# Two-layer stack of short convolution, sliding-window sink attention and SwiGLU

A Trainium2 kernel in Tile, and a series of changes to it. Each change is traced through the code, then its result is given.

Activations are held feature-major as eight [128, 512] tiles `hs`, and each fp32 product of a projection or of attention is three F32R matmuls over a high and a low part (`mm3`), accumulated in PSUM banks from `ps_mm`, `ps_sc` and `ps_pt`. Weights stream through `wraw` by DMA; ScalarE rounds the high part and VectorE subtracts to get the low part. A `Residual` object gathers sums of squares in `acc`, turns them into per-token factors through `token_rstd` and `token_rows` (one shared bank, `ps_sm`), and updates `hs` in two halves of 256 tokens, mostly while the next projection is already running. Data dependencies and slot reuse are tracked by the framework, while the blocks under `tc.manual_schedule` fix the order of the named engines' queues as written. Attention works by head pair, with its stages interleaved by the string `ORDER`.

## The reference

~~~python
import math
import jax, jax.numpy as jnp
from jax import lax
import numpy as np
D_MODEL = 1024
BATCH = 1
SEQ = 512
DEPTH = 2
N_A = DEPTH // 2
N_B = DEPTH - N_A
CONV_W = 3
HEAD_DIM = 64
N_HEADS = D_MODEL // HEAD_DIM
N_KV_HEADS = 4
GROUP = N_HEADS // N_KV_HEADS
WINDOW = 128
BLOCK = 128
ROT_DIM = HEAD_DIM // 4
ROPE_THETA = 500000.0
D_FF = ((8 * D_MODEL // 3 + 255) // 256) * 256
EPS = 1e-6
NEG = -1e30
kernel_name = "yoco_shortconv_swa_sink_hybrid"
def rmsnorm(x, g):
    xf = x.astype(jnp.float32)
    r = lax.rsqrt(jnp.mean(xf * xf, axis=-1, keepdims=True) + EPS)
    return (xf * r).astype(x.dtype) * g
def rope_tables(seq_len, dtype):
    inv_freq = ROPE_THETA ** (-jnp.arange(0, ROT_DIM, 2, dtype=jnp.float32) / ROT_DIM)
    ang = jnp.arange(seq_len, dtype=jnp.float32)[:, None] * inv_freq[None, :]
    return jnp.cos(ang)[:, None, :].astype(dtype), jnp.sin(ang)[:, None, :].astype(dtype)
def partial_rotary(t, cos, sin):
    half = ROT_DIM // 2
    t1, t2, rest = t[..., :half], t[..., half:ROT_DIM], t[..., ROT_DIM:]
    return jnp.concatenate([t1 * cos - t2 * sin, t2 * cos + t1 * sin, rest], axis=-1)
def causal_depthwise_conv3(u, w):
    s = u.shape[1]
    up = jnp.pad(u, ((0, 0), (CONV_W - 1, 0), (0, 0)))
    return up[:, 0:s] * w[0] + up[:, 1:s + 1] * w[1] + up[:, 2:s + 2] * w[2]
def short_conv_mixer(h, w_in, conv_w, w_out):
    bcx = h @ w_in
    b_gate, c_gate, u = jnp.split(bcx, 3, axis=-1)
    y = b_gate * causal_depthwise_conv3(c_gate * u, conv_w)
    return y @ w_out
def swiglu(h, w_gate_up, w_down):
    g, u = jnp.split(h @ w_gate_up, 2, axis=-1)
    return (jax.nn.silu(g) * u) @ w_down
def sliding_window_sink_attention(q, k, v, sinks):
    bsz, s = q.shape[0], q.shape[1]
    nb = s // BLOCK
    qb = q.reshape(bsz, nb, BLOCK, N_KV_HEADS, GROUP, HEAD_DIM)
    def with_prev(t):
        tb = t.reshape(bsz, nb, BLOCK, N_KV_HEADS, HEAD_DIM)
        prev = jnp.concatenate([jnp.zeros_like(tb[:, :1]), tb[:, :-1]], axis=1)
        return jnp.concatenate([prev, tb], axis=2)
    kk, vv = with_prev(k), with_prev(v)
    scale = 1.0 / math.sqrt(HEAD_DIM)
    scores = jnp.einsum('bnqhgd,bnkhd->bnhgqk', qb, kk).astype(jnp.float32) * scale
    qi = jnp.arange(BLOCK)[:, None]
    kj = jnp.arange(2 * BLOCK)[None, :]
    diff = BLOCK + qi - kj
    band = (diff >= 0) & (diff < WINDOW)
    not_pad = (jnp.arange(nb)[:, None, None] > 0) | (kj[None] >= BLOCK)
    valid = band[None] & not_pad
    scores = jnp.where(valid[None, :, None, None], scores, NEG)
    sink = jnp.broadcast_to(
        sinks.astype(jnp.float32).reshape(N_KV_HEADS, GROUP)[None, None, :, :, None, None],
        scores.shape[:-1] + (1,))
    probs = jax.nn.softmax(jnp.concatenate([scores, sink], axis=-1), axis=-1)[..., :-1]
    out = jnp.einsum('bnhgqk,bnkhd->bnqhgd', probs.astype(v.dtype), vv)
    return out.reshape(bsz, s, N_HEADS * HEAD_DIM)
def setup_inputs(seed: int = 0) -> dict:
    key = jax.random.key(seed)
    ks = jax.random.split(key, 24)
    f32 = jnp.float32
    D, F = D_MODEL, D_FF
    QD = N_HEADS * HEAD_DIM
    KVD = N_KV_HEADS * HEAD_DIM
    def nrm(k, shape, fan_in):
        return jax.random.normal(k, shape, f32) * (fan_in ** -0.5)
    def gain(k, shape):
        return 1.0 + 0.05 * jax.random.normal(k, shape, f32)
    return {
        "x": jax.random.normal(ks[0], (BATCH, SEQ, D), f32),
        "a_pre_norm": gain(ks[1], (N_A, D)),
        "a_w_in": nrm(ks[2], (N_A, D, 3 * D), D),
        "a_conv_w": nrm(ks[3], (N_A, CONV_W, D), CONV_W),
        "a_w_out": nrm(ks[4], (N_A, D, D), D),
        "a_post_norm": gain(ks[5], (N_A, D)),
        "ffn_pre_norm": gain(ks[6], (DEPTH, D)),
        "ffn_w_gate_up": nrm(ks[7], (DEPTH, D, 2 * F), D),
        "ffn_w_down": nrm(ks[8], (DEPTH, F, D), F),
        "ffn_post_norm": gain(ks[9], (DEPTH, D)),
        "kv_norm": gain(ks[10], (D,)),
        "w_kv": nrm(ks[11], (D, 2 * KVD), D),
        "b_pre_norm": gain(ks[12], (N_B, D)),
        "b_w_q": nrm(ks[13], (N_B, D, QD), D),
        "b_sinks": 0.5 * jax.random.normal(ks[14], (N_B, N_HEADS), f32),
        "b_w_o": nrm(ks[15], (N_B, QD, D), QD),
        "b_post_norm": gain(ks[16], (N_B, D)),
    }
def reference(x, a_pre_norm, a_w_in, a_conv_w, a_w_out, a_post_norm,
              ffn_pre_norm, ffn_w_gate_up, ffn_w_down, ffn_post_norm,
              kv_norm, w_kv,
              b_pre_norm, b_w_q, b_sinks, b_w_o, b_post_norm):
    bsz, s, _ = x.shape
    cos, sin = rope_tables(s, x.dtype)
    h = x
    for l in range(DEPTH):
        if l < N_A:
            mix = short_conv_mixer(rmsnorm(h, a_pre_norm[l]), a_w_in[l], a_conv_w[l], a_w_out[l])
            h = h + rmsnorm(mix, a_post_norm[l])
        else:
            j = l - N_A
            if j == 0:
                kv = rmsnorm(h, kv_norm) @ w_kv
                k_sh, v_sh = jnp.split(kv, 2, axis=-1)
                k_sh = partial_rotary(k_sh.reshape(bsz, s, N_KV_HEADS, HEAD_DIM), cos, sin)
                v_sh = v_sh.reshape(bsz, s, N_KV_HEADS, HEAD_DIM)
            q = (rmsnorm(h, b_pre_norm[j]) @ b_w_q[j]).reshape(bsz, s, N_HEADS, HEAD_DIM)
            q = partial_rotary(q, cos, sin)
            attn = sliding_window_sink_attention(q, k_sh, v_sh, b_sinks[j]) @ b_w_o[j]
            h = h + rmsnorm(attn, b_post_norm[j])
        ff = swiglu(rmsnorm(h, ffn_pre_norm[l]), ffn_w_gate_up[l], ffn_w_down[l])
        h = h + rmsnorm(ff, ffn_post_norm[l])
    return h
_drawn_inputs = setup_inputs
def setup_inputs(seed=0):
    import zlib
    import numpy as np
    out = dict(_drawn_inputs(seed))
    spreads = {}
    factors = {'b_sinks': 5.944}
    for name, (base, spread) in spreads.items():
        noise = np.random.default_rng([zlib.crc32(name.encode()), seed]).standard_normal(out[name].shape)
        drawn = base * np.exp(spread * noise) if base else spread * noise
        out[name] = __import__('jax').numpy.asarray(drawn.astype(out[name].dtype))
    for name, factor in factors.items():
        out[name] = (out[name] * factor).astype(out[name].dtype)
    return out
~~~

## The kernel

This version passes the check below.

~~~python
from contextlib import ExitStack
import numpy as np
import concourse.bass as bass
import concourse.tile as tile
from concourse import mybir
from concourse._compat import with_exitstack
from concourse.masks import make_identity
F32 = mybir.dt.float32
F32R = mybir.dt.float32r
AF = mybir.ActivationFunctionType
ALU = mybir.AluOpType
PSUM = bass.MemoryType.PSUM
P = 128
D = 1024
S = 512
KT = D // P
F = 2816
NF = F // P
ROUNDS = [(0, 6), (6, 14), (14, 22)]
TAIL = 4
LEAD = 2
ORDER = (
    "S0 N1- M0 T0 O- P0 Q0 g0 L0 T1 R- P1 E00 L1 E01 K Q1 Z0 W0 T2 P2 L2 S1 z0 M1 T3 W1 P3 H- L3 W2 G N0 Q2 g1 E10 E11 Q3 Z1 W3 z1"
)
STEP = {
    "S": "scores", "M": "maxima", "E": "exponents", "N": "normalise", "T": "turn", "P": "high",
    "L": "low", "W": "weigh", "O": "out", "Q": "project", "R": "rotate", "H": "split",
    "G": "weights", "g": "weights", "Z": "project", "z": "out",
}
HALVES = [(0, 256), (256, 512)]
HALVES_LAST = HALVES
HD = 64
NH = 16
NKV = 4
NB = 4
EPS = 1e-6
G_APRE, G_APOST, G_KV, G_BPRE, G_BPOST = 0, 8, 16, 24, 32
G_FPRE = (40, 48)
G_FPOST = (56, 64)
G_CONV = 72
N_GAIN = 96
@with_exitstack
def yoco_kernel(
    ctx: ExitStack,
    tc: tile.TileContext,
    xT: bass.AP,
    gains: bass.AP,
    sinks: bass.AP,
    tables: bass.AP,
    w_in: bass.AP,
    w_out: bass.AP,
    w_gu: bass.AP,
    w_dn: bass.AP,
    w_k: bass.AP,
    w_v: bass.AP,
    w_q: bass.AP,
    w_o: bass.AP,
    outT: bass.AP,
):
    nc = tc.nc
    E = mybir.EngineType
    ALL = {E.PE, E.DVE, E.Activation, E.Pool}
    const = ctx.enter_context(tc.tile_pool(name="const", bufs=1))
    big = ctx.enter_context(tc.tile_pool(name="big", bufs=45))
    rows_mix = ctx.enter_context(tc.tile_pool(name="rows_mix", bufs=8))
    wraw = ctx.enter_context(tc.tile_pool(name="wraw", bufs=3))
    wsp = ctx.enter_context(tc.tile_pool(name="wsp", bufs=7))
    sqs = ctx.enter_context(tc.tile_pool(name="sqs", bufs=2))
    small = ctx.enter_context(tc.tile_pool(name="small", bufs=3))
    ps_mm = ctx.enter_context(tc.tile_pool(name="ps_mm", bufs=3, space=PSUM))
    ps_sc = ctx.enter_context(tc.tile_pool(name="ps_sc", bufs=2, space=PSUM))
    ps_pt = ctx.enter_context(tc.tile_pool(name="ps_pt", bufs=2, space=PSUM))
    ps_sm = ctx.enter_context(tc.tile_pool(name="ps_sm", bufs=1, space=PSUM))
    VW = (2 * NKV + 1) * HD
    uid = [0]
    def name(s):
        uid[0] += 1
        return f"{s}_{uid[0]}"
    def slot(s, dt=F32, w=S):
        return big.tile([P, w], dt, tag="slot", name=name(s), padded_shape=[P, S])
    turn = [0]
    def bank(s, pool=None):
        if pool is None:
            pool = (ps_mm, ps_sc, ps_pt, ps_mm, ps_sc, ps_pt, ps_mm)[turn[0] % 7]
            turn[0] += 1
        return pool.tile([P, S], F32, tag="bank", name=name(s))
    def mix_rows(s, dt=F32, w=S):
        return rows_mix.tile([P, w], dt, tag="mix", name=name(s), padded_shape=[P, VW])
    ident = const.tile([P, P], F32, name="ident")
    make_identity(nc, ident)
    ones = const.tile([P, P], F32, name="ones")
    nc.vector.memset(ones, 1.0)
    mhalf = const.tile([P, 4], F32, name="mhalf")
    nc.vector.memset(mhalf, -0.5)
    gt = const.tile([P, N_GAIN], F32, name="gt")
    tb = const.tile([P, 2 * S + 2 * P], F32, name="tb")
    snk = const.tile([P, NH], F32, name="snk")
    nsnk = const.tile([P, NH], F32, name="nsnk")
    def g(col, k):
        return gt[:, col + k : col + k + 1]
    def split_weights(src, n=KT * P, raw=None, cuts=None):
        if raw is None:
            raw = wraw.tile([P, KT * P], F32, tag="raw", name=name("raw"))
            nc.sync.dma_start(raw[:, :n], src)
        hi = wsp.tile([P, KT * P], F32R, tag="whi", name=name("whi"))
        lo = wsp.tile([P, KT * P], F32R, tag="wlo", name=name("wlo"))
        cuts = cuts or [0, n]
        for c0, c1 in zip(cuts, cuts[1:]):
            nc.scalar.activation(hi[:, c0:c1], raw[:, c0:c1], AF.Copy)
            nc.vector.tensor_tensor(
                out=lo[:, c0:c1], in0=raw[:, c0:c1], in1=hi[:, c0:c1].bitcast(F32),
                op=ALU.subtract,
            )
        return hi, lo
    def mm3(out, whi, wlo, xhi, xlo, start, stop, **kw):
        nc.tensor.matmul(out, whi, xlo, start=start, stop=False, **kw)
        nc.tensor.matmul(out, whi, xhi, start=False, stop=False, **kw)
        nc.tensor.matmul(out, wlo, xhi, start=False, stop=stop, **kw)
    waiting = []
    def flush():
        while waiting:
            waiting.pop(0)()
    def split_gain(h, col, k, hi, lo, c0=0, c1=S, wait=False):
        nc.scalar.activation(hi[:, c0:c1], h[:, c0:c1], AF.Copy, scale=g(col, k))
        def low():
            nc.vector.scalar_tensor_tensor(
                out=lo[:, c0:c1], in0=h[:, c0:c1], scalar=g(col, k),
                in1=hi[:, c0:c1].bitcast(F32), op0=ALU.mult, op1=ALU.subtract,
            )
        if wait:
            waiting.append(low)
        else:
            low()
    def add_square(acc, src, k, c0, c1, eng, wait=False):
        if k == KT - 1 and len(acc) > 1:
            nc.scalar.activation(acc[1][:, c0:c1], src, AF.Square)
            return
        acc = acc[0]
        if k == 0:
            nc.scalar.activation(acc[:, c0:c1], src, AF.Square)
            return
        sq = sqs.tile([P, c1 - c0], F32, tag="sq", name=name("sq"), padded_shape=[P, S])
        nc.scalar.activation(sq, src, AF.Square)
        def add():
            eng.tensor_tensor(out=acc[:, c0:c1], in0=acc[:, c0:c1], in1=sq, op=ALU.add)
        if wait:
            waiting.append(add)
        else:
            add()
    def token_rstd(accs, c0, c1, rc, pre=None):
        b0, b1 = c0 // P, c1 // P
        pc = ps_sm.tile([P, S], F32, tag="sm", name=name("pc"))
        for b in range(b0, b1):
            for i, a in enumerate(accs):
                nc.tensor.matmul(
                    pc[:, b : b + 1], a[:, b * P : (b + 1) * P], ones[:, 0:1],
                    start=i == 0, stop=i == len(accs) - 1,
                )
        v = small.tile([P, 4], F32, tag="v", name=name("v"))
        if pre is None:
            nc.vector.tensor_scalar(
                out=v[:, b0:b1], in0=pc[:, b0:b1], scalar1=1.0 / D, scalar2=EPS,
                op0=ALU.mult, op1=ALU.add,
            )
        else:
            for b in range(b0, b1):
                nc.vector.tensor_scalar(
                    out=v[:, b : b + 1], in0=pc[:, b : b + 1], scalar1=pre[1][:, b : b + 1],
                    scalar2=EPS, op0=ALU.mult, op1=ALU.add,
                )
        nc.gpsimd.tensor_tensor(
            out=rc[:, b0:b1], in0=v[:, b0:b1], in1=mhalf[:, b0:b1], op=ALU.pow
        )
    def token_rows(rc, c0, c1, pre=None):
        pb = ps_sm.tile([P, S], F32, tag="sm", name=name("pb"))
        for b in range(c0 // P, c1 // P):
            dg = small.tile([P, P], F32, tag="dg", name=name("dg"))
            nc.vector.tensor_scalar(
                out=dg, in0=ident, scalar1=rc[:, b : b + 1],
                scalar2=None if pre is None else pre[0][:, b : b + 1],
                op0=ALU.mult, op1=ALU.bypass if pre is None else ALU.mult,
            )
            nc.tensor.matmul(pb[:, b * P : (b + 1) * P], ones, dg, start=True, stop=True)
        return pb
    hs = [const.tile([P, S], F32, name=f"h{k}") for k in range(KT)]
    first = [wraw.tile([P, KT * P], F32, tag="raw", name=name("raw")) for _ in range(3)]
    nc.sync.dma_start(gt, gains)
    nc.sync.dma_start(hs[0], xT[0])
    nc.sync.dma_start(first[0][:, : 2 * P], w_in[0, 0, :, : 2 * P])
    nc.sync.dma_start(first[1][:, : 2 * P], w_in[0, 1, :, : 2 * P])
    nc.sync.dma_start(hs[1], xT[1])
    nc.sync.dma_start(first[0][:, 2 * P :], w_in[0, 0, :, 2 * P :])
    nc.sync.dma_start(hs[2], xT[2])
    nc.sync.dma_start(first[1][:, 2 * P :], w_in[0, 1, :, 2 * P :])
    for k in range(3, KT):
        nc.sync.dma_start(hs[k], xT[k])
    nc.sync.dma_start(first[2], w_in[0, 2])
    nc.scalar.dma_start(tb, tables)
    nc.scalar.dma_start(snk, sinks.partition_broadcast(P))
    nc.vector.tensor_scalar(out=nsnk, in0=snk, scalar1=-1.0, scalar2=None, op0=ALU.mult)
    ctab, stab = tb[:, 0:S], tb[:, S : 2 * S]
    mask = tb[:, 2 * S : 2 * S + 2 * P]
    class Residual:
        def __init__(self, mix, gpost, gpres, pre=None, halves=HALVES):
            self.mix, self.gpost, self.gpres, self.pre = mix, gpost, gpres, pre
            self.halves = halves
            self.acc = [slot("acc"), slot("acc")]
            self.mix_rc = small.tile([P, 4], F32, tag="mrc", name=name("mrc"))
            self.mix_rows = slot("mrow")
            self.x = [[None] * KT for _ in gpres]
            if gpres:
                self.acch = slot("acch")
                self.cols = small.tile([P, 4], F32, tag="cols", name=name("cols"))
                self.rows = slot("rrow")
        def split(self, n, k, c0, c1, wait=False):
            if self.x[n][k] is None:
                self.x[n][k] = (slot("xhi", F32R), slot("xlo", F32R))
            split_gain(hs[k], self.gpres[n], k, *self.x[n][k], c0, c1, wait)
        def sums(self, hf):
            token_rstd(self.acc, *self.halves[hf], self.mix_rc, self.pre)
        def factors(self, hf):
            c0, c1 = self.halves[hf]
            pb = token_rows(self.mix_rc, c0, c1, self.pre)
            nc.scalar.activation(self.mix_rows[:, c0:c1], pb[:, c0:c1], AF.Copy)
        def update(self, hf, k0, k1):
            c0, c1 = self.halves[hf]
            for k in range(k0, k1):
                m = self.mix[k]
                nc.vector.tensor_tensor(
                    out=m[:, c0:c1], in0=m[:, c0:c1], in1=self.mix_rows[:, c0:c1], op=ALU.mult
                )
                nc.vector.scalar_tensor_tensor(
                    out=hs[k][:, c0:c1], in0=m[:, c0:c1], scalar=g(self.gpost, k),
                    in1=hs[k][:, c0:c1], op0=ALU.mult, op1=ALU.add,
                )
                if self.gpres:
                    flush()
                    self.split(0, k, c0, c1, True)
                    add_square([self.acch], hs[k][:, c0:c1], k, c0, c1, nc.gpsimd)
                else:
                    (nc.sync, nc.scalar)[k % 2].dma_start(outT[k, :, c0:c1], hs[k][:, c0:c1])
        def others(self):
            for n in range(1, len(self.gpres)):
                for k in range(KT):
                    self.split(n, k, 0, S)
        def next_sums(self, hf):
            token_rstd([self.acch], *HALVES[hf], self.cols)
        def next_rows(self, hf):
            c0, c1 = HALVES[hf]
            pb = token_rows(self.cols, c0, c1)
            nc.scalar.activation(self.rows[:, c0:c1], pb[:, c0:c1], AF.Copy)
        def step(self, hf, k):
            if (hf, k) == (0, 1):
                self.sums(1)
                self.update(0, 4, 7)
            if (hf, k) == (0, 4):
                self.factors(1)
                self.update(0, 7, 8)
                self.update(1, 0, 8)
            if (hf, k) == (1, 3):
                flush()
                self.next_sums(0)
            if (hf, k) == (1, 6):
                self.next_rows(0)
    def project(ps, w, x, halves):
        whi, wlo = w
        for c0, c1 in halves:
            for k in range(KT):
                kk = slice(k * P, (k + 1) * P)
                mm3(ps[:, c0:c1], whi[:, kk], wlo[:, kk], x[k][0][:, c0:c1], x[k][1][:, c0:c1],
                    k == 0, k == KT - 1)
    def project_first(pss, ws, x, then):
        for hf, (c0, c1) in enumerate(HALVES):
            for k in range(KT):
                kk = slice(k * P, (k + 1) * P)
                for ps, (whi, wlo) in zip(pss, ws):
                    mm3(ps[:, c0:c1], whi[:, kk], wlo[:, kk],
                        x[k][0][:, c0:c1], x[k][1][:, c0:c1], k == 0, k == KT - 1)
                then(hf, k)
    FULL = [(0, S)]
    xs = [(slot("xhi", F32R), slot("xlo", F32R)) for _ in range(KT)]
    accx = slot("accx")
    split_gain(hs[0], G_APRE, 0, *xs[0])
    cuts = [0, 2 * P, KT * P]
    ws = [split_weights(None, raw=first[t], cuts=cuts if t < 2 else None) for t in range(3)]
    for k in range(KT):
        if k:
            split_gain(hs[k], G_APRE, k, *xs[k])
    for k in range(KT):
        add_square([accx], hs[k], k, 0, S, nc.gpsimd)
    ys = []
    rows = None
    for f in range(KT):
        if f:
            ws = [split_weights(w_in[f, t]) for t in range(3)]
        pc, pu, pb = bank("pc"), bank("pu"), bank("pb")
        if f == 0:
            for k in range(KT):
                kk = slice(k * P, (k + 1) * P)
                for ps, (whi, wlo) in zip((pc, pu), ws):
                    mm3(ps, whi[:, kk], wlo[:, kk], *xs[k], k == 0, k == KT - 1)
            project(pb, ws[2], xs, FULL)
            rows = slot("rrow")
            cols = small.tile([P, 4], F32, tag="cols", name=name("cols"))
            token_rstd([accx], 0, S, cols)
            pr = token_rows(cols, 0, S)
            nc.scalar.activation(rows, pr, AF.Copy)
        else:
            for ps, w in zip((pc, pu, pb), ws):
                project(ps, w, xs, FULL)
        cr = slot("cr")
        nc.vector.tensor_tensor(out=cr, in0=pc, in1=rows, op=ALU.mult)
        ur = slot("ur")
        nc.vector.tensor_tensor(out=ur, in0=pu, in1=rows, op=ALU.mult)
        cu = slot("cu")
        nc.gpsimd.tensor_tensor(out=cu, in0=cr, in1=ur, op=ALU.mult)
        br = slot("br")
        nc.vector.tensor_tensor(out=br, in0=pb, in1=rows, op=ALU.mult)
        t = slot("t")
        nc.vector.tensor_scalar(
            out=t, in0=cu, scalar1=g(G_CONV, 16 + f), scalar2=None, op0=ALU.mult
        )
        for lag, tap in ((1, 1), (2, 0)):
            nc.vector.scalar_tensor_tensor(
                out=t[:, lag:], in0=cu[:, : S - lag], scalar=g(G_CONV, 8 * tap + f),
                in1=t[:, lag:], op0=ALU.mult, op1=ALU.add,
            )
        y = slot("y")
        nc.gpsimd.tensor_tensor(out=y, in0=t, in1=br, op=ALU.mult)
        hi, lo = slot("yhi", F32R), slot("ylo", F32R)
        nc.scalar.activation(hi, y, AF.Copy)
        nc.vector.tensor_tensor(out=lo, in0=y, in1=hi.bitcast(F32), op=ALU.subtract)
        ys.append((hi, lo))
    def finish(part, take, load, res, ahead):
        tail = range(KT - TAIL, KT)
        ws = {m: load(m) for m in tail}
        ready = []
        with tc.manual_schedule(engines=ALL):
            c0, c1 = res.halves[0]
            for i, m in enumerate(tail):
                take(m, part(m, ws[m], c0, c1), c0, c1, nc.vector)
                if i > 0 and len(ready) < len(ahead):
                    ready.append(ahead[len(ready)]())
            c0, c1 = res.halves[1]
            for i, m in enumerate(tail):
                ps = part(m, ws[m], c0, c1)
                if i == 1:
                    res.factors(0)
                take(m, ps, c0, c1, nc.vector)
                if i == 0:
                    res.sums(0)
                    if len(ready) < len(ahead):
                        ready.append(ahead[len(ready)]())
                if i == 1:
                    res.update(0, 0, 2)
                if i == 2:
                    res.update(0, 2, 4)
        return ready
    def mixer_out(wsrc, x, res, ahead, add=False):
        n = len(x)
        mix = res.mix
        def load(m):
            if not add:
                mix[m] = mix_rows("mix")
            return split_weights(wsrc(m), n * P)
        def part(m, w, c0, c1):
            ps = bank("pmix")
            for k in range(n):
                kk = slice(k * P, (k + 1) * P)
                mm3(ps[:, c0:c1], w[0][:, kk], w[1][:, kk], x[k][0][:, c0:c1], x[k][1][:, c0:c1],
                    k == 0, k == n - 1)
            return ps
        def take(m, ps, c0, c1, eng):
            mc = mix[m][:, c0:c1]
            if add:
                nc.vector.tensor_tensor(out=mc, in0=ps[:, c0:c1], in1=mc, op=ALU.add)
                flush()
                add_square(res.acc, mc, m, c0, c1, eng, eng == nc.vector)
            else:
                nc.vector.tensor_copy(mc, ps[:, c0:c1])
                flush()
                add_square(res.acc, ps[:, c0:c1], m, c0, c1, eng, eng == nc.vector)
        for m in range(KT - TAIL):
            take(m, part(m, load(m), 0, S), 0, S, nc.gpsimd)
        return finish(part, take, load, res, ahead)
    def first_weights(l):
        return [lambda f=f, j=j: split_weights(w_gu[l, f, j]) for f in range(2) for j in range(2)]
    res = Residual([None] * KT, G_APOST, [G_FPRE[0]])
    ws = mixer_out(lambda m: w_out[m], ys, res, first_weights(0))
    def ffn(l, before, ws, gpres, ahead):
        xs, rows = before.x[0], before.rows
        mix = [None] * KT
        c2 = small.tile([P, 4], F32, tag="c2", name=name("c2"))
        res = Residual(mix, G_FPOST[l], gpres, (before.cols, c2),
                       HALVES if gpres else HALVES_LAST)
        def gate(pg, pu):
            gr = slot("gr")
            nc.vector.tensor_tensor(out=gr, in0=pg, in1=rows, op=ALU.mult)
            sg = slot("sg")
            nc.scalar.activation(sg, gr, AF.Sigmoid)
            nc.gpsimd.tensor_tensor(out=gr, in0=gr, in1=sg, op=ALU.mult)
            a = slot("a")
            nc.vector.tensor_tensor(out=a, in0=pu, in1=gr, op=ALU.mult)
            hi, lo = slot("ahi", F32R), slot("alo", F32R)
            nc.scalar.activation(hi, a, AF.Copy)
            nc.vector.tensor_tensor(out=lo, in0=a, in1=hi.bitcast(F32), op=ALU.subtract)
            acts.append((hi, lo))
        def weights(f):
            return [split_weights(w_gu[l, f, j]) for j in range(2)]
        for rd, (f0, f1) in enumerate(ROUNDS):
            acts = []
            if rd == 0:
                pss = [bank("pgu") for _ in ws]
                with tc.manual_schedule(engines=ALL):
                    project_first(pss, ws, xs, before.step)
                    ws = weights(2)
                    more = [bank("pgu") for _ in ws]
                    for i, (ps, w) in enumerate(zip(more, ws)):
                        project(ps, w, xs, [(0, 256)])
                        if i == 0:
                            before.next_sums(1)
                        project(ps, w, xs, [(256, 512)])
                        if i == 0:
                            before.next_rows(1)
                pss += more
                nc.vector.scalar_tensor_tensor(
                    out=c2, in0=before.cols, scalar=1.0 / D, in1=before.cols,
                    op0=ALU.mult, op1=ALU.mult,
                )
                for i in range(0, len(pss), 2):
                    gate(*pss[i : i + 2])
                f0 = 3
            for f in range(f0, f1):
                pss = []
                for w in weights(f):
                    pss.append(bank("pgu"))
                    project(pss[-1], w, xs, FULL)
                gate(*pss)
            f0 = ROUNDS[rd][0]
            final = rd == len(ROUNDS) - 1
            n = f1 - f0
            def load(m):
                return split_weights(w_dn[l, m, :, f0 * P : f1 * P], n * P)
            def part(m, w, c0, c1):
                ps = bank("pdn")
                for k in range(n):
                    kk = slice(k * P, (k + 1) * P)
                    mm3(ps[:, c0:c1], w[0][:, kk], w[1][:, kk],
                        acts[k][0][:, c0:c1], acts[k][1][:, c0:c1], k == 0, k == n - 1)
                return ps
            def take(m, ps, c0, c1, eng):
                if rd == 0:
                    mix[m] = mix_rows("mix")
                    nc.scalar.activation(mix[m], ps, AF.Copy)
                    return
                mc = mix[m][:, c0:c1]
                nc.vector.tensor_tensor(out=mc, in0=ps[:, c0:c1], in1=mc, op=ALU.add)
                if final:
                    flush()
                    add_square(res.acc, mc, m, c0, c1, eng, eng == nc.vector)
            for m in range(KT - (TAIL if final else 0)):
                take(m, part(m, load(m), 0, S), 0, S, nc.gpsimd)
        return res, finish(part, take, load, res, ahead)
    def kv_weights(src):
        return lambda: split_weights(src)
    res, ws = ffn(0, res, ws, [G_KV, G_BPRE], [
        kv_weights(w_k[0]), kv_weights(w_k[1]),
        kv_weights(w_v[:, 0 : KT * P]), kv_weights(w_v[:, KT * P :])])
    xkv, xq = res.x
    wk, wv = ws[:2], ws[2:]
    pk = [bank("pk", ps_pt) for _ in range(2)]
    pv2 = [bank("pv", ps_sc) for _ in range(2)]
    pv = [pv2[j // 2][:, (j % 2) * 256 : (j % 2 + 1) * 256] for j in range(NB)]
    def values(j, k):
        w = wv[k // 4]
        kk = slice((k % 4) * 256, (k % 4 + 1) * 256)
        tk = slice(j * P, (j + 1) * P)
        mm3(pv[j], xkv[k][0][:, tk], xkv[k][1][:, tk], w[0][:, kk], w[1][:, kk],
            k == 0, k == KT - 1)
    swap = [(i + 8) % 16 if i < 16 else i for i in range(32)]
    def rope(ps, eng):
        sh = slot("sh")
        nc.vector.stream_shuffle(sh, ps, swap)
        a = slot("ra")
        nc.vector.tensor_tensor(out=a, in0=ps, in1=rcos, op=ALU.mult)
        eng.tensor_tensor(out=sh, in0=sh, in1=rsin, op=ALU.mult)
        eng.tensor_tensor(out=a, in0=a, in1=sh, op=ALU.add)
        return a
    def rope_split(a, eng):
        hi, lo = slot("rhi", F32R), slot("rlo", F32R)
        nc.scalar.activation(hi, a, AF.Copy)
        eng.tensor_tensor(out=lo, in0=a, in1=hi.bitcast(F32), op=ALU.subtract)
        return hi, lo
    class Queries:
        def __init__(self, t):
            self.t = t
            self.ps = None
        def weights(self):
            self.w = split_weights(w_q[self.t])
        def project(self, part):
            if part == 0:
                self.ps = bank("pq", ps_mm)
            whi, wlo = self.w
            for k in (2 * part, 2 * part + 1):
                kk = slice(k * P, (k + 1) * P)
                mm3(self.ps, whi[:, kk], wlo[:, kk], *xq[k], k == 0, k == KT - 1)
        def rotate(self, eng=nc.gpsimd):
            self.rot = rope(self.ps, eng)
        def split(self, eng=nc.gpsimd):
            self.hi, self.lo = rope_split(self.rot, eng)
    class Heads:
        def __init__(self, t):
            self.t = t
            self.pss, self.pe, self.sums, self.turned = {}, {}, {}, {}
        def spans(self, half):
            return [(i, slice(i * 256 + (P if half == i == 0 else 0), (i + 1) * 256))
                    for i in range(2)]
        def scores(self, half):
            khi, klo = ks[self.t // 4]
            qhi, qlo = qs[self.t].hi, qs[self.t].lo
            self.pss[half] = pss = [bank("psc", ps_sc) for _ in range(2)]
            for i, cc in self.spans(half):
                n = 2 * half + i
                q = slice(n * P, (n + 1) * P)
                kk = slice(max(n - 1, 0) * P, (n + 1) * P)
                for e in range(2):
                    r = slice(e * HD, (e + 1) * HD)
                    mm3(pss[e][:, cc], qhi[r, q], qlo[r, q], khi[r, kk], klo[r, kk], True, True)
        def maxima(self, half):
            pss = self.pss[half]
            mx = small.tile([P, 2, 2], F32, tag="mx", name=name("mx"))
            self.pe[half] = pe = [slot("s") for _ in range(2)]
            for i, cc in self.spans(half):
                for e in range(2):
                    nc.vector.tensor_tensor_reduce(
                        out=pe[e][:, cc], in0=pss[e][:, cc],
                        in1=mask[:, 256 - (cc.stop - cc.start) :],
                        scale=1.0, scalar=-3e38, op0=ALU.add, op1=ALU.max,
                        accum_out=mx[:, e, i : i + 1],
                    )
            nsk = nsnk[:, 2 * self.t : 2 * self.t + 2].unsqueeze(2).to_broadcast([P, 2, 2])
            nm = small.tile([P, 2, 2], F32, tag="nm", name=name("nm"))
            nc.vector.scalar_tensor_tensor(
                out=nm, in0=mx, scalar=-0.125, in1=nsk, op0=ALU.mult, op1=ALU.min
            )
            se = small.tile([P, 2, 2], F32, tag="se", name=name("se"))
            nc.vector.tensor_tensor(out=se, in0=nm, in1=nsk, op=ALU.subtract)
            self.nm, self.se = nm, se
        def exponents(self, half, i):
            pe, nm, se = self.pe[half], self.nm, self.se
            if i == 0:
                rs = small.tile([P, 2, 2], F32, tag="rs", name=name("rs"))
                nc.scalar.activation(se, se, AF.Exp)
                self.sums[half] = se, rs
            se, rs = self.sums[half]
            cc = self.spans(half)[i][1]
            for e in range(2):
                nc.scalar.activation(
                    pe[e][:, cc], pe[e][:, cc], AF.Exp, bias=nm[:, e, i : i + 1],
                    scale=0.125, accum_out=rs[:, e, i : i + 1],
                )
        def normalise(self, half):
            se, rs = self.sums[half]
            pe = self.pe[half]
            nc.vector.tensor_tensor(out=se, in0=se, in1=rs, op=ALU.add)
            rd = small.tile([P, 2, 2], F32, tag="rd", name=name("rd"))
            nc.vector.reciprocal(out=rd, in_=se)
            for i, cc in self.spans(half):
                for e in range(2):
                    nc.vector.tensor_scalar(
                        out=pe[e][:, cc], in0=pe[e][:, cc], scalar1=rd[:, e, i : i + 1],
                        scalar2=None, op0=ALU.mult,
                    )
        def turn(self, j):
            pt = bank("pt", ps_pt)
            nq = 2 if j < NB - 1 else 1
            for e in range(2):
                for typ in range(nq):
                    n = j + typ
                    c = (n % 2) * 256 + (P if typ == 0 else 0)
                    nc.tensor.transpose(
                        pt[:, (e * nq + typ) * P : (e * nq + typ + 1) * P],
                        self.pe[n // 2][e][:, c : c + P], ident,
                    )
            self.turned[j] = (pt, slot("phi", F32R), slot("plo", F32R), nq)
        def high(self, j):
            pt, phi, plo, nq = self.turned[j]
            nc.scalar.activation(phi[:, : 2 * nq * P], pt[:, : 2 * nq * P], AF.Copy)
        def low(self, j):
            pt, phi, plo, nq = self.turned[j]
            wd = 2 * nq * P
            nc.vector.tensor_tensor(
                out=plo[:, :wd], in0=pt[:, :wd], in1=phi[:, :wd].bitcast(F32), op=ALU.subtract
            )
        def weigh(self, j):
            if j == 0:
                self.po = bank("po", ps_mm)
            hk = 2 * (self.t // 4)
            _, phi, plo, nq = self.turned[j]
            for e in range(2):
                vc = slice((2 * hk + 1 + e) * HD, (2 * hk + 3 + e) * HD)
                pc = slice(e * nq * P, (e + 1) * nq * P)
                mm3(self.po[:, j * P : (j + nq) * P], vt[j][0][:, vc], vt[j][1][:, vc],
                    phi[:, pc], plo[:, pc], j == 0 and e == 0, j == NB - 1 and e == 1,
                    skip_group_check=True)
        def out(self):
            hi, lo = slot("ohi", F32R), slot("olo", F32R)
            nc.scalar.activation(hi, self.po, AF.Copy)
            nc.vector.tensor_tensor(out=lo, in0=self.po, in1=hi.bitcast(F32), op=ALU.subtract)
            at.append((hi, lo))
    EARLY = 4
    mix_o = [None] * KT
    class Early:
        def __init__(self, m):
            self.m = m
        def weights(self):
            self.w = split_weights(w_o[self.m, :, : EARLY * P], EARLY * P)
        def project(self):
            self.ps = bank("pe", ps_mm)
            for k in range(EARLY):
                kk = slice(k * P, (k + 1) * P)
                mm3(self.ps, self.w[0][:, kk], self.w[1][:, kk], *at[k], k == 0, k == EARLY - 1)
        def out(self):
            mix_o[self.m] = slot("mixo")
            nc.scalar.activation(mix_o[self.m], self.ps, AF.Copy)
    cols, rows = res.cols, res.rows
    qs = [Queries(t) for t in range(KT)]
    hp = [Heads(t) for t in range(KT)]
    early = [Early(m) for m in range(KT)]
    at = []
    with tc.manual_schedule(engines={E.PE}):
        for t in range(LEAD):
            qs[t].weights()
        for hf, (c0, c1) in enumerate(HALVES):
            for k in range(KT):
                kk = slice(k * P, (k + 1) * P)
                for ps, (whi, wlo) in zip(pk, wk):
                    mm3(ps[:, c0:c1], whi[:, kk], wlo[:, kk],
                        xkv[k][0][:, c0:c1], xkv[k][1][:, c0:c1], k == 0, k == KT - 1)
                values(2 * hf, k)
                res.step(hf, k)
            if hf == 1:
                res.next_sums(1)
            for k in range(KT):
                values(2 * hf + 1, k)
            if hf == 0:
                res.others()
        res.next_rows(1)
        rcos, rsin = slot("rcos"), slot("rsin")
        nc.vector.tensor_tensor(out=rcos, in0=rows, in1=ctab, op=ALU.mult)
        nc.vector.tensor_tensor(out=rsin, in0=rows, in1=stab, op=ALU.mult)
        ks = [rope_split(rope(pk[0], nc.vector), nc.vector)]
        vt = []
        def value_tiles(j):
            pair = []
            for part in ("vhi", "vlo"):
                v = mix_rows(part, F32R, VW)
                nc.gpsimd.memset(v.bitcast(F32), 0.0)
                pair.append(v)
            rc = cols[:, j : j + 1]
            src = pv[j].rearrange("p (h d) -> p h d", d=HD)
            dst = [v[:, HD:].rearrange("p (h d) -> p h d", d=2 * HD)[:, :, :HD] for v in pair]
            nc.scalar.activation(dst[0], src, AF.Copy, scale=rc)
            nc.vector.scalar_tensor_tensor(
                out=dst[1], in0=src, scalar=rc, in1=dst[0].bitcast(F32),
                op0=ALU.mult, op1=ALU.subtract,
            )
            vt.append(pair)
        for j in range(NB):
            value_tiles(j)
        for t in range(LEAD):
            for part in range(4):
                qs[t].project(part)
            if t < LEAD - 1:
                qs[t].rotate(nc.vector)
                qs[t].split(nc.vector)
        qs[LEAD].weights()
    with tc.manual_schedule(engines=ALL):
        for i in range(KT + 2):
            for c in ORDER.split():
                if c == "K":
                    if i == 0:
                        ks.append(rope_split(rope(pk[1], nc.vector), nc.vector))
                    continue
                late = c.endswith("-")
                op, n = c[0], [int(d) for d in c[1:].rstrip("-")]
                t = i - late
                if op in "SMENTPLWO":
                    t -= op in "TPLWO"
                    of = hp
                elif op in "QRH":
                    t += LEAD
                    of = qs
                elif op == "G":
                    t += LEAD + 1
                    of = qs
                else:
                    t = 2 * (t - EARLY - 1) + n.pop(0)
                    of = early
                if 0 <= t < len(of) and not (op in "RH" and t < LEAD - 1):
                    getattr(of[t], STEP[op])(*n)
    res = Residual(mix_o, G_BPOST, [G_FPRE[1]])
    ws = mixer_out(lambda m: w_o[m, :, EARLY * P :], at[EARLY:], res, first_weights(1), add=True)
    res, _ = ffn(1, res, ws, [], [])
    res.sums(1)
    res.update(0, 4, 8)
    res.factors(1)
    res.update(1, 0, 8)
def _lay_out(x, a_pre_norm, a_w_in, a_conv_w, a_w_out, a_post_norm, ffn_pre_norm,
             ffn_w_gate_up, ffn_w_down, ffn_post_norm, kv_norm, w_kv, b_pre_norm, b_w_q,
             b_sinks, b_w_o, b_post_norm):
    c = np.ascontiguousarray
    def cols(v):
        return np.asarray(v).reshape(KT, P).T
    def stationary(w, n):
        w = np.asarray(w)
        k = w.shape[0] // P
        return w.reshape(k, P, n, P).transpose(2, 1, 0, 3).reshape(n, P, k * P)
    heads = np.arange(NH).reshape(NKV // 2, 2, NH // NKV).transpose(0, 2, 1).ravel()
    wq = np.asarray(b_w_q[0]).reshape(D, NH, HD)[:, heads].reshape(D, NH * HD)
    wo = np.asarray(b_w_o[0]).reshape(NH, HD, D)[heads].reshape(NH * HD, D)
    gains = np.concatenate(
        [cols(a_pre_norm[0]), cols(a_post_norm[0]), cols(kv_norm), cols(b_pre_norm[0]),
         cols(b_post_norm[0]), cols(ffn_pre_norm[0]), cols(ffn_pre_norm[1]),
         cols(ffn_post_norm[0]), cols(ffn_post_norm[1])]
        + [cols(a_conv_w[0][i]) for i in range(3)], axis=1)
    half = 8
    inv = np.float32(500000.0) ** (-np.arange(0, 16, 2, dtype=np.float32) / np.float32(16))
    ang = np.arange(S, dtype=np.float32)[None, :] * inv[:, None].astype(np.float32)
    tables = np.zeros((P, 2 * S + 2 * P), np.float32)
    tables[:, :S] = 1.0
    for b in (0, HD):
        tables[b : b + half, :S] = np.cos(ang)
        tables[b + half : b + 2 * half, :S] = np.cos(ang)
        tables[b : b + half, S : 2 * S] = -np.sin(ang)
        tables[b + half : b + 2 * half, S : 2 * S] = np.sin(ang)
    qi, kj = np.arange(P)[:, None], np.arange(2 * P)[None, :]
    diff = P + qi - kj
    tables[:, 2 * S :] = np.where((diff >= 0) & (diff < P), 0.0, -1e30)
    wi = stationary(a_w_in[0], 3 * KT).reshape(3, KT, P, D)
    gu = np.stack([stationary(ffn_w_gate_up[l], 2 * NF).reshape(2, NF, P, D) for l in range(2)])
    kv = np.asarray(w_kv)
    return {
        "xT": c(np.asarray(x)[0].T.reshape(KT, P, S)),
        "gains": c(gains),
        "sinks": c(np.asarray(b_sinks)[0][heads]),
        "tables": tables,
        "w_in": c(wi[[1, 2, 0]].transpose(1, 0, 2, 3)),
        "w_out": c(stationary(a_w_out[0], KT)),
        "w_gu": c(gu.transpose(0, 2, 1, 3, 4)),
        "w_dn": c(np.stack([stationary(ffn_w_down[l], KT) for l in range(2)])),
        "w_k": c(stationary(kv[:, :256], 2)),
        "w_v": c(kv[:, 256:].reshape(KT, P, 256).transpose(1, 0, 2).reshape(P, KT * 256)),
        "w_q": c(stationary(wq, KT)),
        "w_o": c(stationary(wo, KT)),
    }
def kernel(**inputs):
    import concourse.bacc as _bacc
    from concourse.bass_utils import run_bass_kernel_spmd as _run
    nc = _bacc.Bacc("TRN2", target_bir_lowering=False, num_devices=1)
    arrays, args = {}, []
    for n, a in _lay_out(**inputs).items():
        arrays[f"in_{n}_dram"] = a
        args.append(nc.dram_tensor(f"in_{n}_dram", a.shape, mybir.dt.from_np(a.dtype),
                                   kind="ExternalInput").ap())
    args.append(nc.dram_tensor("out_0_dram", (KT, P, S), F32, kind="ExternalOutput").ap())
    with tile.TileContext(nc) as tc:
        yoco_kernel(tc, *args)
    r = _run(nc, [arrays], core_ids=[0])
    return np.ascontiguousarray(r.results[0]["out_0_dram"].reshape(D, S).T)[None]
~~~

## The check

Each version is built for the chip and then run in the instruction-level simulator with its race detector on. The run must end, and the outputs must be finite and agree with the reference within bounds. A version can fail by a data race (a PSUM bank conflict among them), a semaphore race, a deadlock, NaN or inf, wrong values, a read of memory that it has not written, or a refusal by the build. The simulator fills memory that was never written with NaN and refuses most reads of bytes that still belong to an earlier tile. Tile gives a tile its slot at its first write; tiles of one tag take their slots in the order in which the code first writes them, while other ready work may be reordered; a deadlock over slots is found when the kernel is built.

## Change 1, to the kernel above

~~~diff
--- before.py
+++ after.py
@@ -141,12 +141,7 @@
             return
         sq = sqs.tile([P, c1 - c0], F32, tag="sq", name=name("sq"), padded_shape=[P, S])
         nc.scalar.activation(sq, src, AF.Square)
-        def add():
-            eng.tensor_tensor(out=acc[:, c0:c1], in0=acc[:, c0:c1], in1=sq, op=ALU.add)
-        if wait:
-            waiting.append(add)
-        else:
-            add()
+        eng.tensor_tensor(out=acc[:, c0:c1], in0=acc[:, c0:c1], in1=sq, op=ALU.add)
     def token_rstd(accs, c0, c1, rc, pre=None):
         b0, b1 = c0 // P, c1 // P
         pc = ps_sm.tile([P, S], F32, tag="sm", name=name("pc"))
@@ -212,10 +207,10 @@
                 self.acch = slot("acch")
                 self.cols = small.tile([P, 4], F32, tag="cols", name=name("cols"))
                 self.rows = slot("rrow")
-        def split(self, n, k, c0, c1, wait=False):
+        def split(self, n, k, c0, c1):
             if self.x[n][k] is None:
                 self.x[n][k] = (slot("xhi", F32R), slot("xlo", F32R))
-            split_gain(hs[k], self.gpres[n], k, *self.x[n][k], c0, c1, wait)
+            split_gain(hs[k], self.gpres[n], k, *self.x[n][k], c0, c1)
         def sums(self, hf):
             token_rstd(self.acc, *self.halves[hf], self.mix_rc, self.pre)
         def factors(self, hf):
@@ -234,8 +229,7 @@
                     in1=hs[k][:, c0:c1], op0=ALU.mult, op1=ALU.add,
                 )
                 if self.gpres:
-                    flush()
-                    self.split(0, k, c0, c1, True)
+                    self.split(0, k, c0, c1)
                     add_square([self.acch], hs[k][:, c0:c1], k, c0, c1, nc.gpsimd)
                 else:
                     (nc.sync, nc.scalar)[k % 2].dma_start(outT[k, :, c0:c1], hs[k][:, c0:c1])
@@ -374,12 +368,10 @@
             mc = mix[m][:, c0:c1]
             if add:
                 nc.vector.tensor_tensor(out=mc, in0=ps[:, c0:c1], in1=mc, op=ALU.add)
-                flush()
-                add_square(res.acc, mc, m, c0, c1, eng, eng == nc.vector)
+                add_square(res.acc, mc, m, c0, c1, eng)
             else:
                 nc.vector.tensor_copy(mc, ps[:, c0:c1])
-                flush()
-                add_square(res.acc, ps[:, c0:c1], m, c0, c1, eng, eng == nc.vector)
+                add_square(res.acc, ps[:, c0:c1], m, c0, c1, eng)
         for m in range(KT - TAIL):
             take(m, part(m, load(m), 0, S), 0, S, nc.gpsimd)
         return finish(part, take, load, res, ahead)
~~~

The change issues the add in `add_square` and the low-part subtract in `Residual.split` at once, where both could be queued in `waiting`, and drops three of the `flush()` calls. Two things are to be checked: whether the in-order engine queues inside `finish` can always advance with the two `sq` slots of `sqs`, and whether every add into `res.acc` precedes the matmuls of `sums` that read it.

`sqs` has `bufs=2`. In each half of the tail loop `m` = 4, 5 and 6 take one `sq` each, while `m` = 7 meets `k == KT - 1` and squares straight into `acc[1]`. The code now writes `nc.scalar.activation(sq, src, AF.Square)` and, as the next statement, the add that is the only reader of that `sq`. A third square waits for the first `sq`'s add, which is written earlier; that add waits for its own square, earlier writes of `acc` and what stands ahead of it in its queue, all of it written earlier. `update` does the same with adds on `nc.gpsimd`, and `split` writes its subtract right after the `hi` it reads. Every one of these waits points back in written order, so the queues advance.

`res.sums(0)` stands in the second half's loop at `i == 0`, after all four takes of columns 0 to 256. The adds for `m` = 1 to 6 and the square of `m` = 7 on those columns are written before it. `sums(1)` is called in `step` or after `ffn` returns, behind the whole of `finish`. The tracked reads of `acc` therefore wait for complete sums.

Verdict: it passes the check.

Result: the version passed the check.

## Change 2, on top of change 1

~~~diff
--- before.py
+++ after.py
@@ -116,22 +116,13 @@
         nc.tensor.matmul(out, whi, xlo, start=start, stop=False, **kw)
         nc.tensor.matmul(out, whi, xhi, start=False, stop=False, **kw)
         nc.tensor.matmul(out, wlo, xhi, start=False, stop=stop, **kw)
-    waiting = []
-    def flush():
-        while waiting:
-            waiting.pop(0)()
-    def split_gain(h, col, k, hi, lo, c0=0, c1=S, wait=False):
+    def split_gain(h, col, k, hi, lo, c0=0, c1=S):
         nc.scalar.activation(hi[:, c0:c1], h[:, c0:c1], AF.Copy, scale=g(col, k))
-        def low():
-            nc.vector.scalar_tensor_tensor(
-                out=lo[:, c0:c1], in0=h[:, c0:c1], scalar=g(col, k),
-                in1=hi[:, c0:c1].bitcast(F32), op0=ALU.mult, op1=ALU.subtract,
-            )
-        if wait:
-            waiting.append(low)
-        else:
-            low()
-    def add_square(acc, src, k, c0, c1, eng, wait=False):
+        nc.vector.scalar_tensor_tensor(
+            out=lo[:, c0:c1], in0=h[:, c0:c1], scalar=g(col, k),
+            in1=hi[:, c0:c1].bitcast(F32), op0=ALU.mult, op1=ALU.subtract,
+        )
+    def add_square(acc, src, k, c0, c1, eng):
         if k == KT - 1 and len(acc) > 1:
             nc.scalar.activation(acc[1][:, c0:c1], src, AF.Square)
             return
@@ -201,7 +192,6 @@
             self.halves = halves
             self.acc = [slot("acc"), slot("acc")]
             self.mix_rc = small.tile([P, 4], F32, tag="mrc", name=name("mrc"))
-            self.mix_rows = slot("mrow")
             self.x = [[None] * KT for _ in gpres]
             if gpres:
                 self.acch = slot("acch")
@@ -214,15 +204,13 @@
         def sums(self, hf):
             token_rstd(self.acc, *self.halves[hf], self.mix_rc, self.pre)
         def factors(self, hf):
-            c0, c1 = self.halves[hf]
-            pb = token_rows(self.mix_rc, c0, c1, self.pre)
-            nc.scalar.activation(self.mix_rows[:, c0:c1], pb[:, c0:c1], AF.Copy)
+            self.pb = token_rows(self.mix_rc, *self.halves[hf], self.pre)
         def update(self, hf, k0, k1):
             c0, c1 = self.halves[hf]
             for k in range(k0, k1):
                 m = self.mix[k]
                 nc.vector.tensor_tensor(
-                    out=m[:, c0:c1], in0=m[:, c0:c1], in1=self.mix_rows[:, c0:c1], op=ALU.mult
+                    out=m[:, c0:c1], in0=m[:, c0:c1], in1=self.pb[:, c0:c1], op=ALU.mult
                 )
                 nc.vector.scalar_tensor_tensor(
                     out=hs[k][:, c0:c1], in0=m[:, c0:c1], scalar=g(self.gpost, k),
@@ -252,7 +240,6 @@
                 self.update(0, 7, 8)
                 self.update(1, 0, 8)
             if (hf, k) == (1, 3):
-                flush()
                 self.next_sums(0)
             if (hf, k) == (1, 6):
                 self.next_rows(0)
@@ -448,8 +435,7 @@
                 mc = mix[m][:, c0:c1]
                 nc.vector.tensor_tensor(out=mc, in0=ps[:, c0:c1], in1=mc, op=ALU.add)
                 if final:
-                    flush()
-                    add_square(res.acc, mc, m, c0, c1, eng, eng == nc.vector)
+                    add_square(res.acc, mc, m, c0, c1, eng)
             for m in range(KT - (TAIL if final else 0)):
                 take(m, part(m, load(m), 0, S), 0, S, nc.gpsimd)
         return res, finish(part, take, load, res, ahead)
~~~

The change deletes `waiting` and `flush`, and has `update` multiply by the PSUM tile `self.pb` from `factors`, without the SBUF copy `mix_rows`. Two things are to be checked: whether each `update` reads columns that `factors` has written in the tile `self.pb` then names, and whether all reads of a `pb` can complete before the single `ps_sm` bank must serve the next `pc` or `pb`.

`factors(0)` fills columns 0 to 256 of one `pb`, and `update(0, 0, 2)`, `update(0, 2, 4)` and `update(0, 4, 7)` read those columns from it. In `step` at (0, 4), `self.factors(1)` rebinds `self.pb` to a tile written only in columns 256 to 512, and `self.update(0, 7, 8)` then reads columns 0 to 256 of it. That is a fault, but it lies behind step (0, 1), and a slot deadlock is found at build, before any read is executed.

`ps_sm` has `bufs=1`. The first `pb` of `factors` has seven readers: four multiplies in `finish` and three, for `k` = 4 to 6, in step (0, 1). There `self.sums(1)` is written ahead of `self.update(0, 4, 7)`. Its `pc` matmul needs the one slot, which `pb` holds. Its `tensor_scalar` into `v` reads `pc` and stands before the three multiplies on VectorE, where `tc.manual_schedule(engines=ALL)` keeps the written order and whose queue is strict FIFO (the Trainium skill, "PSUM — Partial Sum Buffer").

So the multiplies wait for `v`, `v` for `pc`, `pc` for the slot, and the slot for the multiplies. The circle is closed.

Verdict: it deadlocks.

Result: the version deadlocked.

~~~text
DeadlockException: Deadlock detected!
Tile raw_352_2063 (needed by I-2064, InstDMACopy from kernel.py::104) is waiting for a slot of tag 'raw' of pool 'wraw' (bufs=3); all of that tag's slots are held by raw_321_1898, raw_324_1904, raw_349_2057.
Tile pc_292_1611 (needed by I-1612, InstMatmult from kernel.py::141) is waiting for a slot of tag 'sm' of pool 'ps_sm' (bufs=1); all of that tag's slots are held by pb_263_1472.
If the tiles on a line above must be live at the same time, raise bufs= for their tag or give some of them another tag.
  line 745, in kernel: with tile.TileContext(nc) as tc:
~~~

## Change 3, on top of change 1

This one passes the check and is taken as given; later changes start from it.

~~~diff
--- before.py
+++ after.py
@@ -116,22 +116,13 @@
         nc.tensor.matmul(out, whi, xlo, start=start, stop=False, **kw)
         nc.tensor.matmul(out, whi, xhi, start=False, stop=False, **kw)
         nc.tensor.matmul(out, wlo, xhi, start=False, stop=stop, **kw)
-    waiting = []
-    def flush():
-        while waiting:
-            waiting.pop(0)()
-    def split_gain(h, col, k, hi, lo, c0=0, c1=S, wait=False):
+    def split_gain(h, col, k, hi, lo, c0=0, c1=S):
         nc.scalar.activation(hi[:, c0:c1], h[:, c0:c1], AF.Copy, scale=g(col, k))
-        def low():
-            nc.vector.scalar_tensor_tensor(
-                out=lo[:, c0:c1], in0=h[:, c0:c1], scalar=g(col, k),
-                in1=hi[:, c0:c1].bitcast(F32), op0=ALU.mult, op1=ALU.subtract,
-            )
-        if wait:
-            waiting.append(low)
-        else:
-            low()
-    def add_square(acc, src, k, c0, c1, eng, wait=False):
+        nc.vector.scalar_tensor_tensor(
+            out=lo[:, c0:c1], in0=h[:, c0:c1], scalar=g(col, k),
+            in1=hi[:, c0:c1].bitcast(F32), op0=ALU.mult, op1=ALU.subtract,
+        )
+    def add_square(acc, src, k, c0, c1, eng):
         if k == KT - 1 and len(acc) > 1:
             nc.scalar.activation(acc[1][:, c0:c1], src, AF.Square)
             return
@@ -252,7 +243,6 @@
                 self.update(0, 7, 8)
                 self.update(1, 0, 8)
             if (hf, k) == (1, 3):
-                flush()
                 self.next_sums(0)
             if (hf, k) == (1, 6):
                 self.next_rows(0)
@@ -448,8 +438,7 @@
                 mc = mix[m][:, c0:c1]
                 nc.vector.tensor_tensor(out=mc, in0=ps[:, c0:c1], in1=mc, op=ALU.add)
                 if final:
-                    flush()
-                    add_square(res.acc, mc, m, c0, c1, eng, eng == nc.vector)
+                    add_square(res.acc, mc, m, c0, c1, eng)
             for m in range(KT - (TAIL if final else 0)):
                 take(m, part(m, load(m), 0, S), 0, S, nc.gpsimd)
         return res, finish(part, take, load, res, ahead)
~~~

## Change 4, on top of change 3

~~~diff
--- before.py
+++ after.py
@@ -205,15 +205,13 @@
         def sums(self, hf):
             token_rstd(self.acc, *self.halves[hf], self.mix_rc, self.pre)
         def factors(self, hf):
-            c0, c1 = self.halves[hf]
-            pb = token_rows(self.mix_rc, c0, c1, self.pre)
-            nc.scalar.activation(self.mix_rows[:, c0:c1], pb[:, c0:c1], AF.Copy)
+            self.pb = token_rows(self.mix_rc, *self.halves[hf], self.pre)
         def update(self, hf, k0, k1):
             c0, c1 = self.halves[hf]
             for k in range(k0, k1):
                 m = self.mix[k]
                 nc.vector.tensor_tensor(
-                    out=m[:, c0:c1], in0=m[:, c0:c1], in1=self.mix_rows[:, c0:c1], op=ALU.mult
+                    out=m[:, c0:c1], in0=m[:, c0:c1], in1=self.pb[:, c0:c1], op=ALU.mult
                 )
                 nc.vector.scalar_tensor_tensor(
                     out=hs[k][:, c0:c1], in0=m[:, c0:c1], scalar=g(self.gpost, k),
~~~

The change makes `factors` keep its PSUM tile in `self.pb`, and `update` multiply by that tile instead of by a copy in `mix_rows`. Two things are to be checked: whether the one bank of `ps_sm` can be given to the `pc` of `sums(1)` in the order in which `update` reads `pb`, and whether `update(0, 7, 8)` finds columns 0 to 256 written in the tile `self.pb` then names.

`ps_sm` has `bufs=1`, and a tile gives its slot back after its last access. The `pb` of `factors(0)` is read by four multiplies in `finish`, for `k` = 0 to 3, and by three more in `self.update(0, 4, 7)`. In `step` at (0, 1) the line before that is `self.sums(1)`, which writes a new `pc` of the same tag.

Under `tc.manual_schedule(engines=ALL)` VectorE holds the `tensor_scalar` that reads `pc` into `v`, and behind it the multiplies for `k` = 4 to 6. The Trainium skill, "PSUM — Partial Sum Buffer", states that this queue is strict FIFO. The `pc` matmul waits for the slot; the slot waits for three multiplies; the multiplies wait behind `v`; `v` waits for the `pc` matmul. One slot, two tiles that need it, and no way forward.

At (0, 4), `self.factors(1)` rebinds `self.pb` to a tile written only in columns 256 to 512, and `update(0, 7, 8)` reads columns 0 to 256 of it. That second fault is a bad read at run time; the deadlock arises three steps earlier and already stops the build.

Verdict: it deadlocks.

Result: the version deadlocked.

~~~text
DeadlockException: Deadlock detected!
Tile raw_354_2065 (needed by I-2066, InstDMACopy from kernel.py::104) is waiting for a slot of tag 'raw' of pool 'wraw' (bufs=3); all of that tag's slots are held by raw_323_1900, raw_326_1906, raw_351_2059.
Tile pc_294_1613 (needed by I-1614, InstMatmult from kernel.py::141) is waiting for a slot of tag 'sm' of pool 'ps_sm' (bufs=1); all of that tag's slots are held by pb_264_1473.
If the tiles on a line above must be live at the same time, raise bufs= for their tag or give some of them another tag.
  line 746, in kernel: with tile.TileContext(nc) as tc:
~~~
